# A change to a kernel

A Trainium2 kernel in raw Bass. Each change is traced through the code before it is run; then its result is given, and at the end why.

## The inputs

From the reference program:

~~~python
D_MODEL = 1024
BATCH = 1
SEQ = 256
DEPTH = 2
N_EVEN = (DEPTH + 1) // 2
N_ODD = DEPTH // 2
N_SUB = 3
RMS_EPS = 1e-6
FFN_RES = 0.5
D_FF = ((8 * D_MODEL // 3 + 127) // 128) * 128
POOL_WINDOWS = (2, 4, 8, 16)
POOL_GROUPS = len(POOL_WINDOWS)
POOL_DIM = D_MODEL // 2
POOL_GROUP_DIM = POOL_DIM // POOL_GROUPS
D_SSM = D_MODEL
SSD_HEADDIM = 64
SSD_HEADS = D_SSM // SSD_HEADDIM
SSD_GROUPS = 2
D_STATE = 128
CONV_K = 4
CONV_DIM = D_SSM + 2 * SSD_GROUPS * D_STATE
SSD_CHUNK = 128
IN_AB = POOL_DIM + D_SSM + CONV_DIM + SSD_HEADS
OUT_AB = POOL_DIM + D_SSM
MLA_HEADS = 16
QK_NOPE = 64
QK_ROPE = 32
V_DIM = 64
Q_LORA = 768
KV_LORA = 256
IN_MLA = Q_LORA + KV_LORA + QK_ROPE
ROPE_THETA = 10000.0
Q_BLOCK = 128
DEPTH_2 = 1
MEM_LEN = 256
HEAD_DIM = 64
N_HEADS = D_MODEL // HEAD_DIM
N_KV_GROUPS = 4
HEADS_PER_GROUP = N_HEADS // N_KV_GROUPS
CMP_BLOCK = 32
CMP_STRIDE = 16
SEL_BLOCK = 64
SEL_TOP_N = 16
WINDOW = 512
SEL_Q_CHUNK = 16
CONV_CH = D_MODEL
CONV_WIDTH = 31
def setup_inputs(seed=0):
    out = dict(first_inputs(seed))
    for name, value in second_inputs(seed + 1).items():
        if name != "x":
            out[name + "_2"] = value
    return out
def setup_inputs(seed=0):
    import zlib
    import numpy as np
    out = dict(_drawn_inputs(seed))
    spreads = {}
    factors = {'pool_scale': 6.117,
     'ssd_conv_b': 7.591,
     'ssd_d': 8.0,
     'ssd_norm_g': 4.305,
     'mla_q_norm_g': 8.0,
     'mla_kv_norm_g': 8.0,
     'norm_mix_g_2': 6.385,
     'conv_dw_b_2': 11.392,
     'conv_ln_g_2': 23.351,
     'conv_ln_b_2': 21.917,
     'cmp_pos_2': 3.568,
     'norm_x_g_2': 168.146,
     'norm_ffn_g_2': 11.502,
     'final_norm_g_2': 22.836}
    for name, (base, spread) in spreads.items():
        noise = np.random.default_rng([zlib.crc32(name.encode()), seed]).standard_normal(out[name].shape)
        drawn = base * np.exp(spread * noise) if base else spread * noise
        out[name] = __import__('jax').numpy.asarray(drawn.astype(out[name].dtype))
    for name, factor in factors.items():
        out[name] = (out[name] * factor).astype(out[name].dtype)
    return out
~~~

## The kernel

This version passes the check below. Parts that the changes do not touch are left out, as marked.

~~~python
from contextlib import ExitStack
import math
import numpy as np
import concourse.bass as bass
from concourse import mybir
F32 = mybir.dt.float32
F32R = mybir.dt.float32r
I32 = mybir.dt.int32
ALU = mybir.AluOpType
ACT = mybir.ActivationFunctionType
AX = mybir.AxisListType.X
P = 128
D = 1024
L = 256
# ... lines 15 to 17 left out
FT = FF // P
FG = FT // 2
# ... lines 20 to 23 left out
MODC = 512
N_MOD = 2 * 9 * D // MODC
HEADS = 16
N_CMP = (L - 32) // 16 + 1
COLS = [("c", 8), ("mod_b", 144), ("norm_g", 48), ("pool_scale", 4), ("conv_w", 48), ("conv_b", 12),
# ... lines 29 to 35 left out
    at, out = 0, {}
# ... lines 37 to 40 left out
COL, NCOL = offsets(COLS)
# ... lines 42 to 47 left out
def build(nc, a):
    n_stream = N_BLOCKS
    ctx = ExitStack()
    with ctx:
# ... lines 52 to 71 left out
        cols = sb("cols", [P, NCOL])
        small = sb("small", [P, NSML])
        cst = sb("cst", [P, NCST])
        modc = sb("modc", [P, 144])
# ... lines 76 to 86 left out
        ps = [ctx.enter_context(nc.psum_tensor(f"ps{i}", [P, 512], F32)) for i in range(8)]
        gate_dram = nc.dram_tensor("gate_scratch", [6, D], F32, kind="Internal").ap()
        u_dram = nc.dram_tensor("u_scratch", [HEADS, P, 384], F32, kind="Internal").ap()
        def col(name, i=0, n=1):
            return cols[:, COL[name][0] + i:COL[name][0] + i + n]
        def cs(name, lo=0, hi=None, rows=P):
            s, e = CST[name]
            return cst[0:rows, s + lo:(e if hi is None else s + hi)]
        def sm(name, lo=0, hi=None, rows=slice(0, P)):
# ... lines 96 to 112 left out
        mod_step = sem("mod_product_added")
# ... lines 114 to 116 left out
        mod_cols, mod_added = sem("mod_columns"), sem("mod_added")
# ... lines 118 to 120 left out
        block = ctx.enter_context(nc.Block())
        E, VE, TE, GE = nc.scalar, nc.vector, nc.tensor, nc.gpsimd
# ... lines 123 to 141 left out
            def _(act):
                split_hi(act, h)
            @block.vector
            def _(dve):
                split_lo(dve, h)
# ... lines 147 to 154 left out
        def _(sp):
# ... lines 156 to 165 left out
            def one(h):
                sp.wait_ge(lo_done, h - RING + 1)
                by_tile = BY_TILE <= h < BY_TILE + 24 or Z_BY_TILE <= h < Z_BY_TILE + 8
                if by_tile:
                    base = BY_TILE if h >= BY_TILE else Z_BY_TILE
                    first, tile = h - (h - base) % 8, (h - base) % 8
# ... lines 172 to 206 left out
        PRE = 4
        modp = ar(1616, MODC)
        modp_first = [modp, tmp[:, 0, :], tmp[:, 1, :], act_s[:, 0, :]]
        mraw = [[ar(2128 + (2 * pair + half) * 4 * MODC, 4, MODC) for half in range(2)] for pair in range(3)]
        def mod_pair(c):
            return c % 3 if isinstance(c, int) and c < PRE else 1
        def mod_load(act, half, c, extra=0):
            if isinstance(c, int) and c < 3:
                pass
            elif isinstance(c, int) and c <= PRE:
                act.wait_ge(mod_step, max((c - 3) * 8 + 4 * half + 4, extra))
            else:
                act.wait_ge(mod_step, c * 8 + 4 * (half - 1))
            pair = mod_pair(c)
            act.dma_start(mraw[pair][half], (a["mod_w"][c, half, :, :] if isinstance(c, int) else
                          a["mod_w"][bass.ds(c, 1), half, :, :].rearrange("a p n -> p (a n)"))
                          .rearrange("p (t n) -> p t n", t=4)).then_inc(mod_landed[pair][half], 16)
        def mod_landings(c):
# ... lines 225 to 239 stand in the diff
                    dve.wait_ge(mod_step, c * 8 + k)
                    VE.scalar_tensor_tensor(out=total, in0=w, scalar=cact[:, k:k + 1], in1=total,
                                              op0=ALU.mult, op1=ALU.add).then_inc(mod_step, 1)
        def mod_turn(pe, c, first=False):
            pe.wait_ge(mod_step, c * 8 + 8)
            if not first:
                pe.wait_ge(mod_added, c)
            total, at = (modp_first[c], 4 * c) if first else (modp, 0)
            for j in range(4):
                last = TE.matmul(ps[7][:, at + j:at + j + 1], total[:, j * P:(j + 1) * P], cs("ones", 0, 1), start=True, stop=True)
            last.then_inc(mod_cols, 1)
        def mod_add(dve, c):
            dve.wait_ge(mod_cols, c + 1)
            sl = slice(c * 4, c * 4 + 4) if isinstance(c, int) else bass.ds(c * 4, 4)
# ... lines 254 to 259 stand in the diff
                for half in range(2):
                    mod_load(act, half, c)
            act.wait_ge(first_in.sem, first_in.n)
            E.activation(cact[:, :], col("c", 0, 8), ACT.Silu).then_inc(A.sem, A.up())
        silu_at = A.n
        def bias_products():
            @block.tensor
            def _(pe):
                pe.wait_ge(G.sem, 2)
                pe.wait_ge(inputs.sem, inputs.n)
                TE.matmul(ps[0][0:16, :], relx, oh, start=True, stop=True).then_inc(T.sem, T.up())
                for q in range(QT):
                    for n in range(N_CMP):
                        d0 = 256 + q * P - (16 * n + 31)
                        last = TE.matmul(ps[1][:, (q * 16 + n) * 16:(q * 16 + n + 1) * 16], ohd[:, d0:d0 + P],
# ... lines 275 to 285 left out
        def normalize(src, dst, src_ready, landed_first=None, scale_after=0):
            pooled = {}
            halves = (slice(0, 512), slice(512, 1024))
            for q in range(QT):
# ... lines 290 to 299 left out
                def _(pool):
                    pool.wait_ge(A.sem, A.n)
                    GE.tensor_scalar(st[:, 8 + q:9 + q], st[:, 2 * q:2 * q + 1], st[:, 2 * q + 1:2 * q + 2], EPS,
                                       ALU.add, ALU.add).then_inc(G.sem, G.up())
# ... lines 304 to 321 left out
        def _(act):
            for half in range(2):
                mod_load(act, half, 3)
# ... lines 325 to 328 left out
        def _(dve):
            for c in range(2, PRE):
                mod_products(dve, c, range(KT), first=True)
        @block.tensor
        def _(pe):
            pe.wait_ge(first_in.sem, first_in.n)
            mod_turn(pe, 0, first=True)
        bias_at = bias_products()
        @block.tensor
        def _(pe):
            for c in range(1, PRE):
                mod_turn(pe, c, first=True)
        @block.vector
        def _(dve):
            dve.wait_ge(mod_cols, PRE)
            VE.tensor_tensor(modc[:, 0:4 * PRE], ps[7][:, 0:4 * PRE], col("mod_b", 0, 4 * PRE), ALU.add).then_inc(mod_added, PRE)
        @block.scalar
        def _(act):
            for half in range(2):
                mod_load(act, half, PRE, extra=8 * PRE)
        rstd_diag = ar(XN - 256, QT, P)
        junk = ar(XN, 2 * QT, 512)
        def squares(src, ready):
            for q in range(QT):
# ... lines 353 to 364 left out
                def _(pool):
                    pool.wait_ge(A.sem, pooled[1])
                    GE.tensor_scalar(st[:, 8 + q:9 + q], st[:, 2 * q:2 * q + 1], st[:, 2 * q + 1:2 * q + 2], EPS,
                                       ALU.add, ALU.add).then_inc(G.sem, G.up())
# ... lines 369 to 372 left out
                def _(dve):
                    dve.wait_ge(G.sem, at)
                    VE.tensor_scalar(rstd_diag[:, q, :], ident, st[:, 16 + q:17 + q], None, ALU.mult).then_inc(V.sem, V.up())
# ... lines 376 to 379 left out
        def turn(src, n_kt, segs=None, scale=None, shift=None, kt0=0, dst=None, ready=None, done=False, mods_before=0):
# ... lines 381 to 386 left out
            elif segs:
# ... lines 388 to 397 left out
                def _(dve):
                    dve.wait_ge(A.sem, A.n)
                    for q in range(QT):
                        for s, (b, e) in enumerate(segs):
                            i = q * n + s
                            VE.tensor_scalar(st[:, 8 + i:9 + i], st[:, i:i + 1], 1.0 / (e - b), EPS,
                                               ALU.mult, ALU.add).then_inc(V.sem, V.up())
                @block.gpsimd
                def _(pool):
                    pool.wait_ge(V.sem, V.n)
                    GE.tensor_tensor(st[:, 16:16 + 2 * n], st[:, 8:8 + 2 * n],
                                       st[:, 60:61].to_broadcast([P, 2 * n]), ALU.pow).then_inc(G.sem, G.up())
# ... lines 410 to 424 left out
            def in_bank(kt):
                if by_tokens:
                    place = (4, 5, 0, 1, 6, 7, 6, 7)[kt]
                else:
                    place = 4 + kt if kt < 4 else 6 + kt % 2
                lo = L if by_tokens and kt >= 6 else 0
                return ps[place][:, lo:lo + L]
            def transpose_tile(kt, qs):
                @block.tensor
                def _(pe):
                    if kt == 0 and qs[0] == 0:
                        pe.wait_ge(A.sem, entry[1])
                    if mods_before and kt == (5 if by_tokens else 3) and qs[0] == 0:
                        pe.wait_ge(mod_added, mods_before)
# ... lines 439 to 486 left out
                def _(act):
                    act.wait_ge(V.sem, emptied[kt])
                    act.wait_ge(A.sem, emptied[kt + 1])
                    E.activation(hi2, src2, ACT.Copy).then_inc(A.sem, A.up())
# ... lines 491 to 496 left out
                def _(dve):
                    dve.wait_ge(A.sem, hi_step[kt])
                    VE.tensor_tensor(lo2, src2, hi2.bitcast(F32), ALU.subtract).then_inc(V.sem, V.up())
# ... lines 500 to 516 left out
            def _(act):
                act.wait_ge(V.sem, V.n)
                act.wait_ge(T.sem, T.n)
                act.wait_ge(used, blocks["pe"])
                E.activation(t_hi[:, kt:kt + n, :].rearrange("p a b -> p (a b)"), src, ACT.Copy).then_inc(A.sem, A.up())
            @block.vector
            def _(dve):
                dve.wait_ge(A.sem, A.n)
                VE.tensor_tensor(t_lo[:, kt:kt + n, :].rearrange("p a b -> p (a b)"), src,
                                   t_hi[:, kt:kt + n, :].rearrange("p a b -> p (a b)").bitcast(F32), ALU.subtract).then_inc(V.sem, V.up())
# ... lines 527 to 529 left out
        def gate_row(kind):
# ... lines 531 to 534 left out
            def _(pool):
                pool.wait_ge(mod_added, min(N_MOD, kind[0] // 4 + 2))
                pool.wait_ge(V.sem, V.n)
                GE.tensor_scalar(gcol[:, :], modc[:, kind[0]:kind[0] + 8], float(kind[1]), None, ALU.mult).then_inc(G.sem, G.up())
# ... lines 539 to 622 left out
            def _(act):
                act.wait_ge(T.sem, T.n)
                act.wait_ge(used, blocks["pe"])
                act.wait_ge(V.sem, V.n)
                E.activation(tmp[0:n, 0, 0:L], bank[0:n, 0:L], ACT.Copy).then_inc(A.sem, A.up())
# ... lines 628 to 642 left out
            def _(pe):
                pe.wait_ge(A.sem, A.n)
                for q in range(QT):
                    last = TE.transpose(bank[:, q * n:(q + 1) * n], tmp[0:n, 0, q * P:(q + 1) * P], ident[0:n, 0:n])
                last.then_inc(T.sem, T.up())
# ... lines 648 to 680 left out
        def mod_first(c, place_free=False):
            @block.scalar
            def _(act):
                if not place_free:
                    act.wait_ge(V.sem, V.n)
                    act.wait_ge(T.sem, T.n)
# ... lines 687 to 693 stand in the diff
            A0, V0 = A.n, V.n
# ... lines 695 to 701 stand in the diff
                        pe.wait_ge(lo_done, h0 + j + 1 + RING * i)
                        if which == 0 and not (first and call == 0):
                            pe.wait_ge(gated, hb + 2 * i + (t - 1))
                        wh = w_hi[:, slot(j), :].rearrange("p (k c) -> p k c", c=P)
                        wl = w_lo[:, slot(j), :].rearrange("p (k c) -> p k c", c=P)
                        for k in range(KT):
                            if first and j == 0 and fresh:
# ... lines 709 to 713 left out
                if last_body:
                    for q in range(QT):
                        qs = slice(q * P, (q + 1) * P)
                        for f, t in ((0, 0), (1, 0), (0, 1), (1, 1)) if q == 0 else ((0, 0), (0, 1), (1, 0), (1, 1)):
# ... lines 718 to 724 left out
                            if q == 1 and f == 1:
                                last.then_inc(used, 1)
                            elif t == 1:
# ... lines 728 to 734 stand in the diff
                    j = 4 + t
                    pe.wait_ge(lo_done, h0 + j + 1 + RING * i)
                    pe.wait_ge(gate_lo, hb + t + 1 + 2 * i)
                    for q in range(QT):
                        qs = slice(q * P, (q + 1) * P)
                        for f in range(2):
                            fs = slice(f * 512, (f + 1) * 512)
                            last = triple(ps[2 * q + f][:, :], g_hi[:, t, qs], g_lo[:, t, qs],
# ... lines 743 to 749 stand in the diff
                if static:
                    if h + RING * i >= n_stream:
                        return
# ... lines 753 to 758 left out
            def lo_next(dve, i, j, static):
                h = h0 + j + RING
                if static:
# ... lines 762 to 769 left out
            def act_body(act, i, static, mod, more):
                for t in range(2):
                    hi_next(act, i, 2 * t, static)
# ... lines 773 to 776 left out
                    hi_next(act, i, 2 * t + 1, static)
                    if mod is not None and more:
                        mod_load(act, t, mod + 1)
# ... lines 780 to 793 stand in the diff
                    dve.wait_ge(gate_hi, hb + t + 1 + 2 * i)
# ... lines 795 to 811 stand in the diff
                        pe.wait_ge(V.sem, V0)
# ... lines 813 to 821 stand in the diff
                        with act.Fori(lo, hi) as i:
                            act_body(act, i, False, mod_of(i), True)
                    else:
                        m = mod_of(lo)
                        act_body(act, lo, True, m, m is not None and lo + 1 < n_mod)
                @block.vector
# ... lines 828 to 836 stand in the diff
                return None
# ... lines 838 to 850 stand in the diff
                            gate_row(residual)
                        emit(i, i + 1, no_mod)
            else:
                emit(0, 1, no_mod)
                emit(1, FG - 1, no_mod)
                if residual is not None:
                    gate_row(residual)
                emit(FG - 1, FG, no_mod)
            blocks["pe"] = h0 + FG * RING
            blocks["hi"] = min(n_stream, h0 + FG * RING + RING - 2)
# ... lines 861 to 867 stand in the diff
                for f in range(2):
                    @block.vector
                    def _(dve):
# ... lines 871 to 878 left out
                        if kind is not None:
# ... lines 880 to 884 left out
                            VE.tensor_tensor(x[:, q, fs], x[:, q, fs], product[:, f, :], ALU.add).then_inc(V.sem, V.up())
                        else:
                            VE.tensor_tensor(x[:, q, fs], x[:, q, fs], ps[2 * q + f][:, :], ALU.add).then_inc(V.sem, V.up())
                        x_ready[q, f] = V.n
        def norm_x(gain, mods=None, ready=None, mods_before=0):
            if mods is not None:
                sh, sc = mods
                @block.vector
                def _(dve):
# ... lines 894 to 896 left out
                    dve.wait_ge(mod_added, (max(sh, sc) + 8) // 4)
                    VE.scalar_tensor_tensor(out=sg[:, :], in0=modc[:, sc:sc + 8], scalar=1.0, in1=gain(0, 8),
                                              op0=ALU.add, op1=ALU.mult).then_inc(V.sem, V.up())
                turn(lambda q: x[:, q, :], KT, [(0, D)], lambda k: sg[:, k:k + 1], lambda k: modc[:, sh + k:sh + k + 1],
                     dst=lambda q: ar(XN, QT, D)[:, q, :], ready=ready or dict(x_ready), done=ready is not None,
                     mods_before=mods_before)
# ... lines 903 to 905 left out
        def mod_at(layer, which):
            return layer * 72 + which * 8
        owed[0] = RING - 2
# ... lines 909 to 915 stand in the diff
        up = ar(6180, 4, 272)
        zT = ar(7268, KT, L)
        xdt, xde = ar(9316, QT, D), ar(0, D)
# ... lines 919 to 928 left out
        def _(pool):
            pool.wait_ge(T.sem, T.n)
            pool.wait_ge(used, blocks["pe"])
            GE.memset(xb[:, :, 0:3], 0.0).then_inc(G.sem, G.up())
            GE.memset(up[:, :, 0:16], 0.0).then_inc(G.sem, G.up())
        def step_sizes():
            at = T.n
            @block.vector
            def _(dve):
                dve.wait_ge(T.sem, at)
                for q in range(QT):
                    VE.tensor_tensor(dtr[:, q, :], ps[7][:, q * 16:(q + 1) * 16], rowv[:, 0:16], ALU.add).then_inc(V.sem, V.up())
# ... lines 941 to 950 left out
            def _(act):
                act.wait_ge(V.sem, V.n)
                E.activation(dte, dtu, ACT.Exp).then_inc(A.sem, A.up())
                E.activation(alog, rowv[:, 16:32], ACT.Exp).then_inc(A.sem, A.up())
            @block.vector
            def _(dve):
                dve.wait_ge(A.sem, A.n)
                VE.tensor_scalar(dtu, dte, 1.0, None, ALU.add).then_inc(V.sem, V.up())
            @block.scalar
            def _(act):
                act.wait_ge(V.sem, V.n)
                E.activation(dtv, dtu, ACT.Ln).then_inc(A.sem, A.up())
            @block.vector
            def _(dve):
                dve.wait_ge(A.sem, A.n)
                VE.tensor_tensor(dtm, dtm, dtv, ALU.add).then_inc(V.sem, V.up())
                VE.tensor_scalar(adt, dtu, -1.0, None, ALU.add).then_inc(V.sem, V.up())
# ... lines 968 to 973 left out
                VE.tensor_tensor(dtr, dtm, dte, ALU.add).then_inc(V.sem, V.up())
# ... lines 975 to 979 left out
        def xbc_copy(pair, bank):
# ... lines 981 to 994 left out
            def _(act):
                act.wait_ge(A.sem, copied[pair])
                for tl in (2 * pair, 2 * pair + 1):
                    E.activation(xc[:, tl, :], xb[:, tl, 0:L], ACT.Identity, scale=col("conv_w", tl),
                                 bias=col("conv_b", tl)).then_inc(A.sem, A.up())
            first_tap = A.n
            @block.vector
            def _(dve):
                dve.wait_ge(A.sem, first_tap)
                for k in range(1, 4):
                    for tl in (2 * pair, 2 * pair + 1):
                        VE.scalar_tensor_tensor(out=xc[:, tl, :], in0=xb[:, tl, k:k + L], scalar=col("conv_w", 12 * k + tl),
                                                in1=xc[:, tl, :], op0=ALU.mult, op1=ALU.add).then_inc(V.sem, V.up())
# ... lines 1008 to 1012 left out
            def _(act):
                act.wait_ge(V.sem, tapped[pair])
                E.activation(xc[:, 2 * pair:2 * pair + 2, :], xc[:, 2 * pair:2 * pair + 2, :], ACT.Silu).then_inc(A.sem, A.up())
# ... lines 1016 to 1037 left out
        def running_sums():
            @block.tensor
            def _(pe):
                pe.wait_ge(V.sem, small_at["dt"])
                for c in range(QT):
                    TE.matmul(ps[3][:, c * 16:(c + 1) * 16], cs("upper"), adt[:, c, :], start=True, stop=True)
                TE.matmul(ps[3][:, 32:48], cs("ones"), adt[:, 0, :], start=True, stop=True).then_inc(T.sem, T.up())
# ... lines 1045 to 1053 left out
            def _(act):
                act.wait_ge(V.sem, small_at["sums"])
                E.activation(dend, dend, ACT.Exp).then_inc(A.sem, A.up())
# ... lines 1057 to 1067 left out
            def _(act):
                act.wait_ge(T.sem, at)
                E.activation(btok[:, :, :].rearrange("p a b -> p (a b)"), ps[6][:, 0:2 * P], ACT.Copy).then_inc(A.sem, A.up())
# ... lines 1071 to 1096 left out
            def _(dve):
                dve.wait_ge(T.sem, at - 1)
                dve.wait_ge(A.sem, narrow_at)
                VE.tensor_copy(cbt, ps[7][:, :]).then_inc(V.sem, V.up())
            small_at["cb"] = V.n
            @block.scalar
            def _(act):
                act.wait_ge(T.sem, at)
                for g in range(2):
                    E.activation(state[:, g * 512:(g + 1) * 512], ps[2 + g][:, :], ACT.Copy).then_inc(A.sem, A.up())
# ... lines 1107 to 1151 left out
        def _(act):
            act.dma_start(u_dram, u_keep[:, :].unsqueeze(1)
                          .to_broadcast([HEADS, P, 384])).then_inc(scratch.sem, scratch.up(16))
        windows = (2, 4, 8, 16)
        win_buf = [[ar(11364 + (2 * g + k) * 272, 272) for k in range(2)] for g in range(4)]
        WIN_LAST = (1, 0, 1, 0)
        @block.gpsimd
        def _(pool):
            pool.wait_ge(A.sem, copied[7])
            for step in range(7):
                pool.wait_ge(G.sem, G.n)
                for g, win in enumerate(windows):
                    w_ = 2 ** step
                    out = win_buf[g][WIN_LAST[g]]
                    total = win_buf[g][1 - WIN_LAST[g]]
# ... lines 1167 to 1206 left out
                    def _(act):
                        act.wait_ge(used, h + 1)
                        E.activation(zT[:, 2 * pair:2 * pair + 2, :].rearrange("p a b -> p (a b)"), ps[pair % 2][:, :],
                                     ACT.Silu).then_inc(A.sem, A.up())
# ... lines 1211 to 1213 left out
        def place(n):
# ... lines 1215 to 1294 left out
        def gating(quad):
            bank, two = ps[4 + quad % 2], slice(2 * quad, 2 * quad + 2)
            @block.vector
            def _(dve):
                dve.wait_ge(T.sem, y_at[2 * quad + 1])
                for i in range(2):
                    t = 2 * quad + i
                    VE.scalar_tensor_tensor(out=xc[:, t, :], in0=xc[:, t, :], scalar=dcol[:, t:t + 1],
                                            in1=bank[:, i * L:(i + 1) * L], op0=ALU.mult, op1=ALU.add).then_inc(V.sem, V.up())
# ... lines 1304 to 1309 left out
            def _(act):
                act.wait_ge(V.sem, gated_at[quad])
                E.activation(zT[:, two, :], xc[:, two, :], ACT.Square).then_inc(A.sem, A.up())
            square_at[quad] = A.n
        def pooled():
# ... lines 1315 to 1324 left out
            for half in range(2):
                @block.scalar
                def _(act):
                    act.wait_ge(T.sem, at)
                    for g in (2 * half, 2 * half + 1):
                        E.activation(t_hi[:, 8 + g, :], ps[2 + half][:, (g % 2) * L:(g % 2 + 1) * L], ACT.Copy,
                                     scale=col("pool_scale", g)).then_inc(A.sem, A.up())
# ... lines 1332 to 1363 left out
        def group_sums():
# ... lines 1365 to 1376 left out
            def _(dve):
                dve.wait_ge(T.sem, at)
                VE.tensor_scalar(wide, ps[7][:, 0:4], 1.0 / 512, EPS, ALU.mult, ALU.add).then_inc(V.sem, V.up())
            at = V.n
            @block.gpsimd
            def _(pool):
                pool.wait_ge(V.sem, at)
                GE.tensor_tensor(root, wide, st[:, 60:61].to_broadcast([P, 4]), ALU.pow).then_inc(G.sem, G.up())
# ... lines 1385 to 1407 left out
                def _(act):
                    act.wait_ge(used, z_at)
                    act.wait_ge(V.sem, scaled_at)
                    E.activation(t_hi[:, two, :], xc[:, two, :], ACT.Copy).then_inc(A.sem, A.up())
# ... lines 1412 to 1415 left out
                def _(dve):
                    dve.wait_ge(A.sem, y_hi[quad])
                    VE.tensor_tensor(t_lo[:, two, :], xc[:, two, :], t_hi[:, two, :].bitcast(F32), ALU.subtract).then_inc(V.sem, V.up())
# ... lines 1419 to 1421 left out
        def beside():
# ... lines 1423 to 1425 left out
            if between[0] == 2:
                group_scale()
                mod_first(PRE + FG)
            if between[0] in (7, 8, 9, 10):
                @block.vector
                def _(dve):
                    mod_products(dve, PRE + FG, range(2 * between[0] - 14, 2 * between[0] - 12))
        turned["at"] = (V.n, A.n)
        meanwhile.append(beside)
        rows_product(12, D, kind=(mod_at(0, 5), 1.0), put_off=True, tile_of=lambda k: 8 + k if k < 4 else k - 4)
        meanwhile.clear()
        @block.tensor
        def _(pe):
            mod_turn(pe, PRE + FG)
        mod_first(PRE + FG + 1, place_free=True)
        add_residual((mod_at(0, 5), 1.0))
        @block.vector
# ... lines 1443 to 1451 stand in the diff
                at.append(at[-1] + P * len(kts))
            width = at[-1]
# ... lines 1454 to 1456 left out
            for step in range(n + 3):
                h = step
                if prepare is not None and h < n:
                    prepare(h, prep_done, prep_free, start)
                h = step - 1
                if 0 <= h < n:
# ... lines 1463 to 1466 left out
                    def _(pe):
                        pe.wait_ge(V.sem, sc_free.get(h - 2, start[0]))
                        pe.wait_ge(A.sem, prep_done.get(h, start[1]))
# ... lines 1470 to 1493 left out
                    def _(act):
                        act.wait_ge(V.sem, V.n)
                        for q in range(QT):
                            E.activation(sl[:, at[q]:at[q + 1]], sl[:, at[q]:at[q + 1]], ACT.Exp,
                                         scale=1.0 if bias is None else -1.0,
                                         bias=nm[:, q:q + 1], accum_out=sums[:, q:q + 1]).then_inc(A.sem, A.up())
                            exp_done[h] = A.n
                h = step - 2
                if 0 <= h < n:
# ... lines 1503 to 1505 left out
                    def _(pe):
                        pe.wait_ge(A.sem, exp_done[h])
                        pe.wait_ge(A.sem, pt_evac.get(h - 2, 0))
# ... lines 1509 to 1513 left out
                    def _(act):
                        act.wait_ge(T.sem, s_used[h])
                        E.activation(tmp[:, h % 2, 0:width], pbank[:, 0:width], ACT.Copy).then_inc(A.sem, A.up())
                        pt_evac[h] = A.n
                h = step - 3
                if 0 <= h < n:
# ... lines 1520 to 1522 left out
                    def _(pe):
                        pe.wait_ge(A.sem, pt_evac[h])
                        pe.wait_ge(V.sem, out_done.get(h - 2, start[0]))
                        for q, kts in enumerate(spans):
                            for i, kt in enumerate(kts):
                                c = at[q] + i * P
                                last = TE.matmul(obank[:, q * dv:(q + 1) * dv], tmp[:, h % 2, c:c + P], values(h, kt),
# ... lines 1530 to 1533 left out
                    def _(dve):
                        dve.wait_ge(T.sem, pv_done[h])
# ... lines 1536 to 1542 stand in the diff
        vm = ar(8192, QT, D)
        om = ar(10240, QT, D)
        qk = ar(12288, 2, 512)
# ... lines 1546 to 1552 left out
        def _(dve):
# ... lines 1554 to 1566 left out
            for q in range(QT):
                VE.tensor_scalar(ang[:, q, :], cs("invf"), posf[:, q:q + 1], None, ALU.mult).then_inc(V.sem, V.up())
            dve.wait_ge(V.sem, V.n)
            VE.tensor_scalar(rnd, ang, 1.0 / TWO_PI, big, ALU.mult, ALU.add).then_inc(V.sem, V.up())
            dve.wait_ge(V.sem, V.n)
            VE.tensor_scalar(rnd, rnd, -big, None, ALU.add).then_inc(V.sem, V.up())
            for c in parts:
                dve.wait_ge(V.sem, V.n)
                VE.scalar_tensor_tensor(out=ang, in0=rnd, scalar=-c, in1=ang, op0=ALU.mult, op1=ALU.add).then_inc(V.sem, V.up())
# ... lines 1576 to 1578 left out
            VE.scalar_tensor_tensor(out=rnd, in0=ang, scalar=math.pi / 2, in1=rnd, op0=ALU.add, op1=ALU.add).then_inc(V.sem, V.up())
# ... lines 1580 to 1583 left out
        def _(act):
            act.wait_ge(V.sem, V.n)
            E.activation(sinr, ang, ACT.Sin).then_inc(A.sem, A.up())
            E.activation(cosr, rnd, ACT.Sin).then_inc(A.sem, A.up())
        def rope(dve, dst, src, q, heads, out1, out2):
# ... lines 1589 to 1598 left out
            VE.tensor_tensor(out2, t[2], t[3], ALU.add).then_inc(V.sem, V.up())
            dve.wait_ge(V.sem, V.n)
        rows_product(KT, D, put_off=True)
# ... lines 1602 to 1607 stand in the diff
        def _(dve):
            dve.wait_ge(T.sem, T.n)
            dve.wait_ge(used, blocks["pe"])
            dve.wait_ge(A.sem, A.n)
# ... lines 1612 to 1619 left out
        turn(lambda q: qa[:, q, :], KT, [(0, 768), (768, 1024)],
             lambda k: col("q_norm", k) if k < 6 else col("kv_norm", k - 6), None, dst=lambda q: ar(XN - 512, QT, D)[:, q, :])
# ... lines 1622 to 1631 left out
        def _(dve):
            dve.wait_ge(A.sem, A.n)
            for q in range(QT):
                q3 = qm[:, q, :].rearrange("p (h d) -> p h d", d=96)
                rope(dve, None, q3[:, :, 64:96], q, HEADS, q3[:, :, 64:80], q3[:, :, 80:96])
# ... lines 1637 to 1647 left out
        def mla_prepare(h, done, free, start):
            bank = ps[h % 2]
            @block.tensor
            def _(pe):
                pe.wait_ge(V.sem, start[0])
                pe.wait_ge(A.sem, done.get(h - 2, start[1]))
# ... lines 1654 to 1659 left out
            def _(act):
                act.wait_ge(T.sem, T.n)
                act.wait_ge(used, blocks["pe"])
                act.wait_ge(T.sem, free.get(h - 2, 0))
# ... lines 1664 to 1691 left out
        def norm_rows(row):
            for q in range(QT):
# ... lines 1694 to 1701 left out
                def _(pool):
                    pool.wait_ge(A.sem, A.n)
                    GE.tensor_scalar(st[:, 8 + q:9 + q], st[:, 2 * q:2 * q + 1], st[:, 2 * q + 1:2 * q + 2], EPS,
                                       ALU.add, ALU.add).then_inc(G.sem, G.up())
# ... lines 1706 to 1754 left out
        def evac_conv(pair, bank):
            s = act_s[:, pair % 2, 0:L]
            @block.scalar
            def _(act):
                act.wait_ge(T.sem, T.n)
                act.wait_ge(used, blocks["pe"])
                act.wait_ge(V.sem, cin_step.get(pair - 2, cin_at))
                E.activation(s, bank[:, L:2 * L], ACT.Sigmoid).then_inc(A.sem, A.up())
            @block.vector
            def _(dve):
                dve.wait_ge(A.sem, A.n)
                VE.tensor_tensor(cin[:, pair, 30:286], bank[:, 0:L], s, ALU.mult).then_inc(V.sem, V.up())
# ... lines 1767 to 1770 left out
                def _(act):
                    act.wait_ge(T.sem, T.n)
                    act.wait_ge(used, blocks["pe"])
                    E.activation(gates[:, :, :].rearrange("p a b -> p (a b)"), ps[7][:, 0:96], ACT.Sigmoid).then_inc(A.sem, A.up())
        tap_step = {}
        def taps(pair, lo, hi):
            @block.vector
            def _(dve):
                dve.wait_ge(G.sem, G.n)
                for k in range(lo, hi):
                    for tile in (2 * pair, 2 * pair + 1):
                        if k == 0:
                            dve.wait_ge(V.sem, cin_step[tile])
                            VE.tensor_scalar(cv[:, tile, :], cin[:, tile, 0:L], col("dw_w", tile), col("dw_b", tile),
                                               ALU.mult, ALU.add).then_inc(V.sem, V.up())
# ... lines 1786 to 1793 left out
        def _(pool):
            pool.wait_ge(V.sem, V.n)
            pool.wait_ge(A.sem, A.n)
            GE.memset(act_s[:, :, :], 0.0).then_inc(G.sem, G.up())
# ... lines 1798 to 1935 left out
                    def _(act):
                        act.wait_ge(used, h + 1)
                        E.activation(dst[:, 2 * (pair % 4):2 * (pair % 4) + 2, :].rearrange("p a b -> p (a b)"),
                                       ps[pair % 2][:, :], ACT.Copy).then_inc(A.sem, A.up())
# ... lines 1940 to 1943 left out
                def _(act):
                    split_hi(act, ahead)
# ... lines 1946 to 1951 left out
                def _(dve):
                    split_lo(dve, ahead)
# ... lines 1954 to 1988 left out
        def _(act):
            act.wait_ge(V.sem, V.n)
            E.activation(pn, pn, ACT.Exp).then_inc(A.sem, A.up())
# ... lines 1992 to 2020 left out
        def _(act):
            act.wait_ge(T.sem, T.n)
            for q in range(QT):
                E.activation(pc_t[:, :, q * P:(q + 1) * P], ps[6 + q][:, :].rearrange("p (g t) -> p g t", t=P),
                               ACT.Copy).then_inc(A.sem, A.up())
# ... lines 2026 to 2036 left out
        def pass_scores(n):
# ... lines 2038 to 2053 left out
            def _(dve):
# ... lines 2055 to 2057 left out
                for q, (lo, hi) in enumerate(in_q):
                    bias = bias_of[pr % 3][:, h % 2, L - (hi - lo):L]
# ... lines 2060 to 2065 left out
            def _(act):
                act.wait_ge(V.sem, sc_read[n])
                for q, (lo, hi) in enumerate(in_q):
                    E.activation(act_s[:, n % 2, lo:hi], act_s[:, n % 2, lo:hi], ACT.Exp, scale=-1.0,
                                   bias=nm[:, q:q + 1], accum_out=sums[:, q:q + 1]).then_inc(A.sem, A.up())
# ... lines 2071 to 2103 left out
            def _(act):
                act.wait_ge(T.sem, turned_n[n])
                E.activation(tmp[:, n % 2, 0:3 * P], ps[4 + n % 2][:, 0:3 * P], ACT.Copy).then_inc(A.sem, A.up())
# ... lines 2107 to 2125 left out
            def _(act):
                act.wait_ge(T.sem, pv_done[4 * pr + 3])
                E.activation(qT[:, pr, :], ps[6 + pr % 2][:, 0:L], ACT.Copy).then_inc(A.sem, A.up())
# ... lines 2129 to 2145 left out
            def _(dve):
                dve.wait_ge(T.sem, sums_done[0])
                VE.tensor_scalar(mean, sum_bank(0)[:, 0:L], 1.0 / D, None, ALU.mult).then_inc(V.sem, V.up())
# ... lines 2149 to 2159 left out
            def _(act):
                act.wait_ge(V.sem, at)
                E.activation(by_pair(square, pr), by_pair(cv, pr), ACT.Square).then_inc(A.sem, A.up())
# ... lines 2163 to 2176 left out
            def _(dve):
                dve.wait_ge(T.sem, at)
                VE.tensor_scalar(wide, sum_bank(1)[:, 0:QT], 1.0 / D, EPS, ALU.mult, ALU.add).then_inc(V.sem, V.up())
# ... lines 2180 to 2182 left out
            def _(pool):
                pool.wait_ge(V.sem, at)
                GE.tensor_tensor(root, wide, st[:, 60:62], ALU.pow).then_inc(G.sem, G.up())
# ... lines 2186 to 2200 left out
            def _(dve):
                dve.wait_ge(T.sem, at)
                VE.tensor_copy(rstd, bank[:, 0:L]).then_inc(V.sem, V.up())
# ... lines 2204 to 2206 left out
            def _(dve):
                dve.wait_ge(V.sem, sum_read[7])
                VE.tensor_tensor(by_pair(cv, pr), by_pair(cv, pr), rstd.unsqueeze(1).to_broadcast([P, 2, L]),
                                   ALU.mult).then_inc(V.sem, V.up())
# ... lines 2211 to 2231 left out
            def _(dve):
                dve.wait_ge(A.sem, conv_hi[pr])
                VE.tensor_tensor(t_lo[:, two, :], cv[:, two, :], t_hi[:, two, :].bitcast(F32), ALU.subtract).then_inc(V.sem, V.up())
# ... lines 2235 to 2268 left out
                def _(act):
                    E.activation(by_pair(v, pr), by_pair(v, pr), ACT.Sigmoid).then_inc(A.sem, A.up())
                if v is gattn:
                    @block.vector
                    def _(dve):
                        dve.wait_ge(A.sem, A.n)
                        VE.tensor_tensor(by_pair(gattn, pr), by_pair(gattn, pr), by_pair(qT, pr), ALU.mult).then_inc(V.sem, V.up())
# ... lines 2276 to 2317 left out
                def _(dve):
                    dve.wait_ge(A.sem, y_hi[pr])
                    VE.tensor_tensor(t_lo[:, to, :], gattn[:, two, :], t_hi[:, to, :].bitcast(F32), ALU.subtract).then_inc(V.sem, V.up())
# ... lines 2321 to 2343 left out
        def evac_rows(dst, func):
            def keep(q):
# ... lines 2346 to 2350 left out
        def _(pe):
            pe.wait_ge(later.sem, later.n)
# ... lines 2353 to 2480 left out
def kernel(**inputs):
# ... lines 2482 to 2484 left out
    mod = i["mod_w"].reshape(2, 2, 4, P, 18, MODC).transpose(0, 4, 1, 3, 2, 5).reshape(N_MOD, 2, P, 4 * MODC)
# ... lines 2486 to 2500 left out
~~~

## The check

Each version is built for the chip and then run in the instruction-level simulator with its race detector on. The run must end, and the outputs must be finite and agree with the reference within bounds. A version can fail by a data race, a semaphore race, a deadlock, NaN or inf, wrong values, a read of memory that it has not written, or a refusal by the build. The simulator fills memory that was never written with NaN and refuses most reads of bytes that still belong to an earlier tile.

## Change 1, to the kernel above

~~~diff
--- before.py
+++ after.py
@@ -225,15 +225,19 @@
             if isinstance(c, int) and c < PRE:
                 return 16 * (c // 3 + 1)
             return c * 16 - 16 * (PRE - 2)
-        def mod_products(dve, c, ks, first=False):
+        def mod_place(n):
+            return ar(2128 + n * MODC if n < 8 else 10320 + (n - 8) * MODC, MODC)
+        def mod_products(dve, c, ks, first=False, kept=None):
             for k in ks:
                 half, t = k // 4, k % 4
                 w = mraw[mod_pair(c)][half][:, t, :]
                 if t == 0:
                     dve.wait_ge(mod_landed[mod_pair(c)][half], mod_landings(c))
-                total = modp_first[c] if first else modp
+                total = modp_first[c] if first else kept[0] if kept else modp
                 if k == 0:
-                    if not first:
+                    if kept:
+                        dve.wait_ge(mod_cols, kept[1])
+                    elif not first:
                         dve.wait_ge(mod_cols, c)
                     VE.tensor_scalar(total, w, cact[:, k:k + 1], None, ALU.mult).then_inc(mod_step, 1)
                 else:
@@ -254,6 +258,25 @@
             bl = slice(COL["mod_b"][0] + c * 4, COL["mod_b"][0] + c * 4 + 4) if isinstance(c, int) \
                 else bass.ds(c * 4 + COL["mod_b"][0], 4)
             VE.tensor_tensor(modc[:, sl], ps[7][:, 0:4], cols[:, bl], ALU.add).then_inc(mod_added, 1)
+        kept_at = {}
+        def mods_turn(lo, hi, at):
+            @block.tensor
+            def _(pe):
+                pe.wait_ge(mod_added, lo)
+                pe.wait_ge(mod_step, 8 * hi)
+                for c in range(lo, hi):
+                    for j in range(4):
+                        i = at + 4 * (c - lo) + j
+                        last = TE.matmul(ps[7][:, i:i + 1], mod_place(kept_at[c])[:, j * P:(j + 1) * P], cs("ones", 0, 1),
+                                         start=True, stop=True)
+                last.then_inc(mod_cols, hi - lo)
+        def mods_add(lo, hi, at):
+            @block.vector
+            def _(dve):
+                dve.wait_ge(mod_cols, hi)
+                bias = COL["mod_b"][0]
+                VE.tensor_tensor(modc[:, 4 * lo:4 * hi], ps[7][:, at:at + 4 * (hi - lo)],
+                                 cols[:, bias + 4 * lo:bias + 4 * hi], ALU.add).then_inc(mod_added, hi - lo)
         @block.scalar
         def _(act):
             for c in range(3):
@@ -687,7 +710,7 @@
                     act.wait_ge(used, blocks["pe"])
                 for half in range(2):
                     mod_load(act, half, c)
-        def ffn(call, n_mod, mod0, residual, next_mod=None):
+        def ffn(call, n_mod, mod0, residual, next_mod=None, keep={}, turned_mods=None):
             h0 = blocks["pe"]
             assert blocks["hi"] == h0 + RING
             hb = 2 * FG * call
@@ -695,7 +718,7 @@
             fresh = turned["at"] == (V.n, A.n)
             def slot(j):
                 return (h0 + j) % RING
-            def pe_body(pe, i, first, last_body, mod):
+            def pe_body(pe, i, first, last_body, mod, kept):
                 for t in range(2):
                     for which in range(2):
                         j = 2 * t + which
@@ -728,7 +751,7 @@
                                 last.then_inc(T.sem, T.up())
                                 acc_step[q, f] = T.n
                         if q == 0:
-                            if mod is not None:
+                            if mod is not None and not kept:
                                 mod_turn(pe, mod)
                     return
                 for t in range(2):
@@ -743,7 +766,7 @@
                                           w_hi[:, slot(j), fs], w_lo[:, slot(j), fs], False,
                                           first and t == 0, last_body and t == 1)
                     last.then_inc(used, 1)
-                    if t == 0 and mod is not None:
+                    if t == 0 and mod is not None and not kept:
                         mod_turn(pe, mod)
             def hi_next(act, i, j, static):
                 h = h0 + j + RING
@@ -780,14 +803,14 @@
                 if not (static and i == FG - 1):
                     hi_next(act, i, 4, static)
                     hi_next(act, i, 5, static)
-            def dve_body(dve, i, static, mod):
+            def dve_body(dve, i, static, mod, kept):
                 for t in range(2):
                     if mod is not None:
-                        mod_products(dve, mod, range(4 * t, 4 * t + 2))
+                        mod_products(dve, mod, range(4 * t, 4 * t + 2), kept=kept)
                     lo_next(dve, i, 2 * t, static)
                     gate_first = t == 1 and static and i == FG - 1
                     if mod is not None and not gate_first:
-                        mod_products(dve, mod, range(4 * t + 2, 4 * t + 4))
+                        mod_products(dve, mod, range(4 * t + 2, 4 * t + 4), kept=kept)
                     dve.wait_ge(silu_done, hb + t + 1 + 2 * i)
                     VE.tensor_tensor(act_s[:, t, L:2 * L], ps[4 + t][:, L:2 * L], act_s[:, t, 0:L],
                                      ALU.mult).then_inc(gated, 1)
@@ -795,17 +818,26 @@
                     VE.tensor_tensor(g_lo[:, t, :], act_s[:, t, L:2 * L], g_hi[:, t, :].bitcast(F32),
                                      ALU.subtract).then_inc(gate_lo, 1)
                     if mod is not None and gate_first:
-                        mod_products(dve, mod, range(4 * t + 2, 4 * t + 4))
+                        mod_products(dve, mod, range(4 * t + 2, 4 * t + 4), kept=kept)
                     lo_next(dve, i, 2 * t + 1, static)
                 late = static and i == FG - 1
                 if not late:
                     lo_next(dve, i, 4, static)
-                if mod is not None:
+                if mod is not None and not kept:
                     mod_add(dve, mod)
                 if not late:
                     lo_next(dve, i, 5, static)
             def emit(lo, hi, mod_of):
                 loop = hi - lo > 1
+                place = keep.get(lo)
+                if place is not None:
+                    assert not loop
+                    kept_at[mod0 + lo] = place
+                freed = keep.get("freed", 0)
+                def kept(i):
+                    if place is None:
+                        return None
+                    return mod_place(place), freed
                 @block.tensor
                 def _(pe):
                     if lo == 0 and not fresh:
@@ -813,9 +845,9 @@
                         pe.wait_ge(A.sem, A0)
                     if loop:
                         with pe.Fori(lo, hi) as i:
-                            pe_body(pe, i, False, False, mod_of(i))
+                            pe_body(pe, i, False, False, mod_of(i), kept(i))
                     else:
-                        pe_body(pe, lo, lo == 0, lo == FG - 1, mod_of(lo))
+                        pe_body(pe, lo, lo == 0, lo == FG - 1, mod_of(lo), kept(lo))
                 @block.scalar
                 def _(act):
                     if loop:
@@ -828,9 +860,9 @@
                 def _(dve):
                     if loop:
                         with dve.Fori(lo, hi) as i:
-                            dve_body(dve, i, False, mod_of(i))
+                            dve_body(dve, i, False, mod_of(i), kept(i))
                     else:
-                        dve_body(dve, lo, True, mod_of(lo))
+                        dve_body(dve, lo, True, mod_of(lo), kept(lo))
             def with_mod(i):
                 return i + mod0
             def no_mod(i):
@@ -838,13 +870,17 @@
             if n_mod:
                 blocks["hi"] = h0 + RING
                 emit(0, 1, with_mod)
+                cuts = [1] + [i for i in keep if i != "freed" and 1 < i < min(n_mod, FG - 1)]
                 if n_mod == FG:
-                    emit(1, FG - 1, with_mod)
+                    for lo, hi in zip(cuts, cuts[1:] + [FG - 1]):
+                        emit(lo, hi, with_mod)
                     if residual is not None:
                         gate_row(residual)
                     emit(FG - 1, FG, with_mod)
                 else:
-                    emit(1, n_mod - 1, with_mod)
+                    cuts = [i for i in cuts if i < n_mod - 1]
+                    for lo, hi in zip(cuts, cuts[1:] + [n_mod - 1]):
+                        emit(lo, hi, with_mod)
                     emit(n_mod - 1, n_mod, with_mod)
                     for i in range(n_mod, FG):
                         if i == FG - 1 and residual is not None:
@@ -861,7 +897,11 @@
             owed[0] = 2
             if next_mod is not None:
                 mod_first(next_mod, place_free=True)
+            if turned_mods is not None:
+                mods_turn(*turned_mods, 0)
             add_residual(residual)
+            if turned_mods is not None:
+                mods_add(*turned_mods, 0)
         acc_step = {}
         def add_residual(kind):
             for q in range(QT):
@@ -909,7 +949,7 @@
         norm_x(lambda k, n: col("norm_g", k, n), (mod_at(0, 0), mod_at(0, 1)), ready=first_norm, mods_before=PRE)
         bias_keep(bias_at)
         turned["at"] = (V.n, A.n)
-        ffn(0, FG, PRE, (mod_at(0, 2), 0.5))
+        ffn(0, FG, PRE, (mod_at(0, 2), 0.5), keep={6: 0, 7: 1, 8: 2, 9: 3, 10: 4}, turned_mods=(PRE + 6, PRE + FG))
         norm_x(lambda k, n: col("norm_g", 8 + k, n), (mod_at(0, 3), mod_at(0, 4)), mods_before=PRE + FG)
         xb = ar(0, 12, 259)
         xc = ar(3108, 12, L)
@@ -1443,9 +1483,11 @@
         def _(dve):
             mod_add(dve, PRE + FG)
         norm_x(lambda k, n: col("norm_g", 16 + k, n), (mod_at(0, 6), mod_at(0, 7)))
-        ffn(1, FG, PRE + FG + 1, (mod_at(0, 8), 0.5), next_mod=PRE + 2 * FG + 1)
-        norm_x(lambda k, n: col("norm_g", 24 + k, n), (mod_at(1, 0), mod_at(1, 1)))
-        ffn(2, N_MOD - PRE - 2 * FG - 1, PRE + 2 * FG + 1, (mod_at(1, 2), 0.5))
+        ffn(1, FG, PRE + FG + 1, (mod_at(0, 8), 0.5), next_mod=PRE + 2 * FG + 1,
+            keep={2: 0, 3: 1, 4: 2, 5: 3, 6: 4, 7: 5, 8: 6, 9: 7, 10: 13, "freed": PRE + FG}, turned_mods=(18, 25))
+        norm_x(lambda k, n: col("norm_g", 24 + k, n), (mod_at(1, 0), mod_at(1, 1)), mods_before=25)
+        ffn(2, N_MOD - PRE - 2 * FG - 1, PRE + 2 * FG + 1, (mod_at(1, 2), 0.5),
+            keep={0: 0, 1: 1, 2: 2, 3: 3, 4: 8, 5: 9, 6: 10, 7: 11, 8: 12, "freed": 25}, turned_mods=(25, 31))
         def attention(n, spans, dk, scores, values, dv, out, scale, bias, prepare=None, v0=0):
             at = [0]
             for kts in spans:
@@ -1536,7 +1578,7 @@
                         dve.wait_ge(A.sem, exp_done[h])
                         out(dve, h, obank, sums, rinv)
                         out_done[h] = V.n
-        norm_x(lambda k, n: col("norm_g", 32 + k, n), (mod_at(1, 3), mod_at(1, 4)))
+        norm_x(lambda k, n: col("norm_g", 32 + k, n), (mod_at(1, 3), mod_at(1, 4)), mods_before=31)
         qa = ar(0, QT, D)
         qm = ar(2048, QT, 1536)
         kf = ar(5120, QT, 1536)
@@ -1602,6 +1644,8 @@
         def keep_qa(q):
             for f in range(2):
                 E.activation(qa[:, q, f * 512:(f + 1) * 512], ps[2 * q + f][:, :], ACT.Copy).then_inc(A.sem, A.up())
+        mods_turn(31, N_MOD, L)
+        mods_add(31, N_MOD, L)
         keep_rows(keep_qa)
         narrow_turn(32, ps[7])
         @block.vector
~~~

### Trace

1. Hunks in order.
- `mod_place(n)`: arena offset 2128+512n for n<8, 10320+512(n−8) above; `mod_products` with `kept` writes `kept[0]` and waits `mod_cols >= kept[1]`.
- `mods_turn`, `mods_add`: batched matmuls into `ps[7][:, at...]`; semaphores `mod_added`, `mod_step`, `mod_cols`; `modc`.
- `ffn` gains `keep`, `turned_mods`.
- `pe_body`, `dve_body`: skip `mod_turn` and `mod_add` when `kept`.
- `emit`: `place`, `kept_at`, `freed`; `cuts` splits the loop.
- After `ffn`: `mods_turn`, `add_residual`, `mods_add`.
- Three `ffn` calls get keeps; `mods_before` 25 and 31.
- `mods_turn(31, 36, L)` and `mods_add` before `keep_rows(keep_qa)`.

2. Numbers. D_FF = ((2730+127)//128)·128 = 2816, FT = 22, FG = 11. N_MOD = 18432/512 = 36, PRE = 4. `ffn` 0 carries mods 4..14, the mixer 15, `ffn` 1 16..26, `ffn` 2 has n_mod = 36−4−22−1 = 9, mods 27..35.

3. Does a place overlap `mraw`? `mraw[pair][half]` starts at 2128+(2·pair+half)·2048. Pair 0 is 2128..6224, pair 1 6224..10320, pair 2 10320..14416. `mod_pair` returns 1 for c ≥ PRE. Places 0..7 tile pair 0 exactly; places 8..13 cover 10320..13392 within pair 2. The loads still in use go to pair 1, outside every place. Pairs 0 and 2 were last read by DVE products of mods 2 and 3, which the `mod_step` chain (`wait_ge(mod_step, c*8+k)`) finishes before any later product.

4. Cuts and the assertion `not loop`.
- Call 0: cuts [1,6,7,8,9]; emits (1,6) as a loop with `keep.get(1)` None, then single trips 6..9, then (10,11). Kept mods 10..14 at places 0..4.
- Call 1: cuts [1,2,...,9], all single; (0,1) and (1,2) are unkept, mods 16, 17. Kept 18..25 at places 0..7, mod 26 at place 13.
- Call 2: cuts [1,2,...,8] filtered to <8, paired with end 8; all single; then (8,9). Mods 27..30 at places 0..3, 31..35 at places 8..12.
The filter tests `i != "freed"` first, so no string is compared with an integer. The assertion holds each time. Trips that were in `Fori` become static; the static branches test `i == FG-1` or `h + RING*i >= n_stream`. Lines 753 to 758 and 762 to 769 are left out.

5. Counts of `mod_cols` and `mod_added`. Call 0: 4 on entry, 10 after mods 4..9. `mods_turn(10,15)` waits `mod_added >= 10`, `mod_step >= 120`; +5 gives 15, add gives 15. Mod 15: `mod_turn` waits 15, ends at 16. Mods 16, 17 give 18. `mods_turn(18,25)` waits 18 and 200, gives 25. `mods_turn(25,31)` waits 25 and 248, gives 31; `kept_at` has 25→7, 26→13, 27..30→0..3. `mods_turn(31,36)` waits 31 and 288, gives 36. Each wait is reachable, and each value is met exactly at a batch end.

6. Are consumers of `modc` served before they block? `gate_row` waits `min(36, kind//4+2)`.
- Call 0 gate: kind 16, needs 6.
- `norm_x` (0,3),(0,4): (32+8)//4 = 10. Mixer gate kind 40 needs 12; 15 is present. `norm_x` (0,6),(0,7) needs 16.
- Call 1 gate: kind 64, needs 18, given by mod 17 in trip 1, before the kept trips.
- `norm_x` (1,0),(1,1): 88//4 = 22 ≤ 25.
- Call 2 gate: kind 88, needs 24 ≤ 25.
- `norm_x` (1,3),(1,4): 112//4 = 28 ≤ 31. Gate (1,5): kind 112, needs 30 ≤ 31.
- (1,6),(1,7): 34, and (1,8): 36, both after `mods_add(31,36)`.
Waits such as 22 fall inside one increment of 7; that single increment is the only one that crosses them. No cycle forms.

7. Reuse of places. Call 1 writes places 0..4 after `mod_cols >= 15`, carried by the last matmul of the batch. The Trainium skill, "TensorE: Matmul & The Clock Gate", states that matmuls end in program order, so that increment covers all reads. Between calls 0 and 1 the mixer uses this arena (`xc` at 3108); DVE has waited on `mod_cols >= 16` and passed `add_residual` and `norm_x` before call 1. Call 2 writes places 0..3 after `mod_cols >= 25`, covering mods 18..21.

8. Do places 7 (5712..6224) and 13 (12880..13392) survive from call 1 to the end of call 2? Between them run `add_residual`, `norm_x` with `dst = ar(XN, QT, D)`, and `mod_first(27)` into pair 1. XN is defined in omitted lines. The first `normalize` runs while mods 0..3 occupy all three pairs, which puts its scratch outside them if it lies at XN; that link is not printed. Call 2 writes 0..3 and 8..12 (10320..12880), ending where place 13 begins.

9. Do places 8..12 survive until `mods_turn(31,36)`, and is the read ordered before later writes? `om` at 10240..12288 and `qk` at 12288..13312 overlap them; both belong to attention, after the q and kv projections, which follow on PE. `vm` (8192..10240), `kf` (5120..8192), `qm` and `qa` do not overlap. The placement of `ang`, `rnd`, `sinr`, `cosr`, written before the turn, is left out. The turn after `keep_qa` uses `ar(XN-512, ...)`, written behind `narrow_turn` and `T.sem` waits that follow the batch on PE.

10. Bank 7, DVE side. `mods_add` reads `ps[7]` after `add_residual`. The following `turn` uses bank 7 at kt 5 (`by_tokens`) or kt 3's guard ahead of kt 5, and waits `mod_added >= mods_before`: 15, 25, 31 match the three batches. For mod 15, the first product waits `mod_cols >= 15`, and `modp` was last read by the turn of mod 9.

11. Bank 7, PE side. `mods_turn` after `ffn` writes columns 0..19, 0..27, 0..23. It waits on `mod_added >= lo`, the last DVE read of those columns by `mod_add`. In call 2, `norm_x` used bank 7 after add 25; its evacuation precedes `ffn` 2's matmuls, which consume the turned tiles. `ffn` itself uses banks 0..3 and 4+t; the last part of `gate_row` is in lines 539 to 622, left out.

12. The last batch. It writes `ps[7][:, 256:276]` with `start=True`; nothing accumulates there. `narrow_turn(32, ps[7])` follows with no printed wait on `mod_added >= 36`. The Trainium skill, "PSUM — Partial Sum Buffer", warns that disjoint columns of one bank still collide, so PE or ACT touching bank 7 while `mods_add` reads it would be a conflict. The printed fragment copies `bank[0:n, 0:L]` on ACT after `T.sem`, `used`, and `V.sem >= V.n`. `mods_turn` and `mods_add` increment neither `T.sem` nor `V.sem`. Columns 0:256 and 256:276 are disjoint, so there is no byte overlap. In time: the copy waits for the narrow product on PE; its bank and its place among the calls are not printed. The PE transposes into `bank[:, 0:64]` wait only on `A.sem`. Whether `keep_rows` or lines 628 to 642 add a closing wait is not printed.

13. Weighing. Assertions, counts, places and the three post-`ffn` batches close on printed lines; no deadlock is found. The open point is step 12: bank 7 is shared between the new batch and `narrow_turn` at disjoint columns, with no printed wait tying them. On the printed lines nothing orders the DVE read against the ACT copy or the PE transposes, so a bank conflict is possible on some schedules. The forecast is a race on bank 7.

Verdict before the run: it fails with a data race (chance of passing: 47 in 100).

### Result

The version failed with a data race.

~~~text
PsumBankConflict: PSUM bank conflict (core 0): DVE READ(ps7) and the earlier PE WRITE(ps7) both use PSUM bank 7, partitions 0-31, and nothing orders them: the earlier instruction is PE instruction #5214 and engine DVE is only synchronized with PE instructions through #5212.
Prior Instruction I-10338 :  PE Matmult out=[dt.float32@ps7_set+32:[[512, 128], [1, 32]]] in=[dt.float32@cst_set:[[913, 32], [1, 32]], dt.float32@tmp_set+128:[[1024, 32], [1, 128]]] start_tensor_calc=True stop_tensor_calc=True is_transpose=True tile_size=(32, 128) tile_position=(0, 0)  update:S[tensor_steps]++1
Current Instruction I-10304 : DVE TensorTensor out=[dt.float32@modc_set+124:[[144, 128], [1, 20]]] in=[dt.float32@ps7_set+256:[[512, 128], [1, 20]], dt.float32@cols_set+132:[[576, 128], [1, 20]]] op=AluOpType.add  update:S[mod_added]+=5
~~~

## Trying a fix

Step 12 found it: PE transpose #5214 writes `ps7+32`, while the `mods_add(31, N_MOD, L)` read of `ps7+256` knows PE only through #5212. PE must wait for `mod_added` 36 before `narrow_turn`; ACT, likely reading bank 7 there, needs the same wait.

~~~diff
--- before.py
+++ after.py
@@ -1648,4 +1648,10 @@
         mods_add(31, N_MOD, L)
         keep_rows(keep_qa)
+        @block.tensor
+        def _(pe):
+            pe.wait_ge(mod_added, N_MOD)
+        @block.scalar
+        def _(act):
+            act.wait_ge(mod_added, N_MOD)
         narrow_turn(32, ps[7])
         @block.vector
~~~

The final add raises `mod_added` from 31 to 36, so both waits end only after its bank 7 read. It depends on the batch already ahead on PE, and no printed line makes it wait for anything in `narrow_turn`, so a cycle is unlikely. The remaining risk is a later conflict hidden by this stop, such as a left-out buffer over places 8 to 12. Chance of passing: 82 in 100.

The patched version passed the check.

The run confirms that the waits end the reported conflict; the patched version was not run on a chip. The PE wait cures the fault. The ACT wait adds more order than the message calls for: "needs the same wait" is unproven and rests on a guess at left-out lines. It holds all ACT work after `keep_rows` behind the add.

## Why change 1 failed

The rule is in the Trainium skill, "PSUM — Partial Sum Buffer": two engines must be kept apart by bank and quadrant, so the offset `L` does not separate them. Before the change, mods 27..35 were all turned and added inside `ffn`, so no such read stood beside `narrow_turn`. By that page a chip is harmed when the accesses overlap in time: a collision error and likely wrong `modc` values (not run).

The trace in hindsight. Step 12 decided it: no printed wait on `mod_added >= 36` before the transposes, with the bank rule applied. Step 5's "met exactly at a batch end" is false for the `mod_added` values 10 and 18, which `mod_add` leaves after mods 9 and 17; both waits are still reached. Step 10 is false in "kt 3's guard ahead of kt 5": without `by_tokens`, `4 + kt` puts kt 3 itself in bank 7; the guard still precedes that write. Step 11's "by `mod_add`" fits calls 0 and 1 only: in call 2, `mod_added >= 25` is the count that `mods_add(18, 25)` leaves. Steps 8, 9 and 11 rested on left-out lines, so step 13 claims too much where it says that the places and the three batches "close on printed lines"; the patched version's pass clears those doubts in the simulator only, and with the added ACT wait in place. The message settles that `keep_rows` does not order the transposes against the add. The second pair in step 12, the ACT copy of `bank[0:n, 0:L]`, was not reported; its place among the calls, and any order beyond its three printed waits, lie in left-out lines, so the pass does not show that it lacked an order before the patch.

To carry over. When a change moves a PSUM access to a new point in the program, find the accesses of other engines to that bank and quadrant around it, reads included, and check that a chain of waits orders each of them before or after it. A separate column range in the same bank and quadrant does not replace that order.
